# A change to a kernel

A Trainium2 kernel in raw Bass. Each change is traced through the code before it is run; then its result is given, and at the end why.

## The inputs

From the reference program:

~~~python
D_MODEL = 1024
BATCH = 1
SEQ = 256
DEPTH = 2
GRID_W = 64
CTX_LEN = 256
D_MIX = 1024
HEAD_DIM = 64
EPS = 1e-6
A_GROUPS = 4
A_WIDTH = A_GROUPS * HEAD_DIM
CHUNK = 128
B_HEADS = 8
B_KV_HEADS = 2
B_GROUP = B_HEADS // B_KV_HEADS
B_WIDTH = B_HEADS * HEAD_DIM
B_KV_WIDTH = B_KV_HEADS * HEAD_DIM
Q_BLOCK = 128
ATTN_SCALE = HEAD_DIM ** -0.5
ROPE_THETA = 10000.0
HALF_ROT = HEAD_DIM // 2
ROPE_FREQS = HALF_ROT // 2
C_HEADS = 4
C_WIDTH = C_HEADS * HEAD_DIM
M_CHUNK = 128
F_BIAS_LO = 3.0
F_BIAS_HI = 6.0
SPLIT_SIZES = (A_WIDTH, A_WIDTH, A_WIDTH,
               B_WIDTH, B_KV_WIDTH, B_KV_WIDTH, B_WIDTH,
               C_WIDTH, C_WIDTH, C_WIDTH, C_WIDTH, C_WIDTH, 4 * C_HEADS)
D_IN = 3 * A_WIDTH + 2 * B_WIDTH + 2 * B_KV_WIDTH + 5 * C_WIDTH + 4 * C_HEADS
N_MIXERS = 2
N_A_LAYERS = (DEPTH + 1) // 2
N_B_LAYERS = DEPTH // 2
ATTN_SCALE_2 = HEAD_DIM ** -0.5
A_DILATED = ((128, 1), (512, 4), (2048, 16))
A_N_GROUPS = 3
B_HEADS_2 = D_MODEL // HEAD_DIM
def setup_inputs(seed=0):
    out = dict(first_inputs(seed))
    for name, value in second_inputs(seed + 1).items():
        if name != "x":
            out[name + "_2"] = value
    return out
def setup_inputs(seed=0):
    import zlib
    import numpy as np
    out = dict(_drawn_inputs(seed))
    spreads = {}
    factors = {'b_ada': 4.506,
     'g_norm': 5.502,
     'b_s': 8.0,
     'g_q': 8.0,
     'g_k': 8.0,
     'g_head': 8.0,
     'norm_mix_2': 8.0,
     'norm_ffn_2': 4.813,
     'rel_bias_2': 4.696,
     'a_q_norm_2': 8.0,
     'a_k_norm_2': 8.0,
     'b_f_bias_2': 8.0,
     'b_q_norm_2': 8.0,
     'b_k_norm_2': 8.0,
     'router_group_b_2': 7.751,
     'router_expert_b_2': 8.0}
    for name, (base, spread) in spreads.items():
        noise = np.random.default_rng([zlib.crc32(name.encode()), seed]).standard_normal(out[name].shape)
        drawn = base * np.exp(spread * noise) if base else spread * noise
        out[name] = __import__('jax').numpy.asarray(drawn.astype(out[name].dtype))
    for name, factor in factors.items():
        out[name] = (out[name] * factor).astype(out[name].dtype)
    return out
~~~

## The kernel

This version passes the check below. Parts that the changes do not touch are left out, as marked.

~~~python
from contextlib import ExitStack
import numpy as np
import concourse.bass as bass
from concourse import mybir
F32 = mybir.dt.float32
F32R = mybir.dt.float32r
ALU = mybir.AluOpType
ACT = mybir.ActivationFunctionType
AX = mybir.AxisListType
D = 1024
KB = D // 128
T = 4
# ... lines 13 to 29 left out
MOE_UNITS = [(x, t) for x, (s, _) in enumerate(EXPERTS) for t in PLACES[s]]
MOE_ITEMS = [(0, 0), (0, 1)] + [it for x in range(1, N_EXP) for it in ((x, 0), (x, 1), (x - 1, 2))] + [(N_EXP - 1, 2)]
R_HOT, R_G16, R_LOGITS = 72, 192, 256
CHUNKS = [(3072, 3344), (1024, 1536), (512, 1024), (0, 512), (2048, 2560), (2560, 3072), (1536, 2048)]
CTX_LAST = [(3328, 3344), (1280, 1536), None, None, (2304, 2560), (2560, 2816), None]
VC, VCC, VC2, VG, VNM, VNF, VBS = 0, 8, 16, 24, 40, 56, 72
NVA = 80
K_ID, K_J, K_U, K_L, K_MU, K_ML, K_ONE, K_COS, K_SIN, K_W4, K_EPS, K_D1, K_D2, K_D3, K_H, K_SIDES, K_SUM = \
    0, 128, 256, 384, 512, 640, 768, 896, 1024, 1152, 1156, 1157, 1165, 1168, 1192, 1208, 1210
NK = 1230
# ... lines 40 to 47 stand in the diff
SIDE_CHUNK = (6, 5)
# ... lines 49 to 54 stand in the diff
        for half in range(2):
            items.append((kind, layer, lo, hi, half))
    for c in range(4):
        chunk("ada", 0, c * 512, c * 512 + 512)
    chunk("win", 0, *CHUNKS[0])
    for n in range(len(CHUNKS)):
        if n + 1 < len(CHUNKS):
            items.append(("win", 0, *CHUNKS[n + 1], 0))
        for kind, layer, c in MODS_BEHIND[0].get(n, ()):
            chunk(kind, layer, c * 512, c * 512 + 512)
        if n + 1 < len(CHUNKS):
            items.append(("win", 0, *CHUNKS[n + 1], 1))
    for c in MODS_DURING[0]:
# ... lines 68 to 73 stand in the diff
            chunk(kind, layer, c * 512, c * 512 + 512)
    for c in MODS_DURING[1]:
        chunk("ada2", 0, c * 512, c * 512 + 512)
    for n in range(2):
        chunk("wout", 1, n * 512, n * 512 + 512)
    for half in range(2):
        for g in range(3):
            for part in range(3):
                lo = g * 3072 + part * 1024 + half * 512
                chunk("awin", 0, lo, lo + 512)
            chunk("ada2", 1, (6 * half + g) * 512, (6 * half + g) * 512 + 512)
        for c in range(6 * half + 3, 6 * half + 6):
            chunk("ada2", 1, c * 512, c * 512 + 512)
    for half in range(2):
        for n in range(2):
            items.append(("awout", 0, n * 512, n * 512 + 512, half))
    items.append(("moe", 0))
    items.append(("bwf", 0))
    for c in range(6):
        chunk("bwin", 0, c * 512, c * 512 + 512)
    for half in range(2):
        for n in range(2):
            items.append(("bwout", 0, n * 512, n * 512 + 512, half))
    items.append(("moe", 1))
    return items
def build(nc, A, out):
    es = ExitStack()
    with es:
# ... lines 102 to 106 left out
        X = sb("X", T * D).rearrange("p (t d) -> p t d", t=T)
        xt_at = nc.sbuf_base
        assert xt_at == ring_at + 4 * (RING * SLOT + T * D)
        XT = sb("XT", KB * 512).rearrange("p (k n) -> p k n", k=KB)
# ... lines 111 to 127 left out
        GRf = sb("GR", 2 * D)
        GR = GRf.rearrange("p (s d) -> p s d", s=2)
        GF = GR[:, 1, :]
# ... lines 131 to 150 left out
        Ef = sb("E", 2 * 768)
        E = Ef.rearrange("p (a n) -> p a n", a=2)
# ... lines 153 to 160 left out
        WB = [split(f"WB_{i}", 2048, at).rearrange("p (c s n) -> p c s n", c=2, s=2)
              for i, at in enumerate((gr_at, pt_at + 4 * 1024))]
# ... lines 163 to 169 left out
        ps = es.enter_context(nc.psum_tensor("ps", [128, 4096], F32))[:, :]
        hankel = nc.dram_tensor("hankel", [2, 3, 48, HANKEL], F32).ap()
        def bank(b, lo=0, hi=512):
            return ps[:, b * 512 + lo:b * 512 + hi]
# ... lines 174 to 200 left out
        def S(name):
            if name not in sem:
                sem[name] = es.enter_context(nc.semaphore(name))
            return sem[name]
# ... lines 205 to 208 left out
        for name in ("const_in", "rows_in", "rows_late", "x_in", "oh_in", "chain_dve", "chain_act", "pe_freed", "dve_freed",
                     "vec_T", "vec_cols", "silu_e", "silu_done", "ada_sums", "ada_cols", "mods_done",
                     "sq_sum", "xs", "xs_T", "xt_act", "xt_dve", "proj", "evict", "a2d", "d2a", "p2d", "d2p",
                     "p2a", "a2p", "row_scores", "row_max", "row_sum", "row_log", "max_rows", "max_T", "shift_rows", "scores", "probs",
                     "pv", "o_used", "xs_hi", "xs_lo", "w0_hi", "w0_lo", "rounded", "gate_rows", "gate_rows_sb", "yT", "yT_act", "yT_dve", "outp", "out_first", "wo_hi", "wo_lo", "wo_lo_dve", "o_hi", "o_lo", "hk_ps", "hk_sb", "hk_out", "hk_in",
# ... lines 214 to 216 left out
                     "groups", "perm_T", "perm_T_sb", "px", "px_act", "px_dve", "lf_abs", "lf_ln", "lf", "cums", "cums_sb", "x_tile", "gained", "moe_y", "yg", "y_rows", "logits_T", "logits_sb",
# ... lines 218 to 222 left out
            def up(self, name, k=1):
                self.n[name] = self.n.get(name, 0) + k
                return self.n[name]
            def at(self, name):
                return self.n.get(name, 0)
        flat = []
        for it in items:
            flat += [it + item for item in MOE_ITEMS] if it[0] == "moe" else [it]
        index = {}
        for n, it in enumerate(flat):
            index[it] = n
# ... lines 234 to 238 left out
        for n, it in enumerate(flat):
            per_slot[n % RING] += 2 if it[0] == "moe" and it[3] < 2 else 1
            fills.append(per_slot[n % RING])
        def dma_item(sp, n):
# ... lines 243 to 247 left out
            else:
                kind, layer, lo, hi, half = it
                w = A[{"ada": "w_ada", "ada2": "w_ada_2", "win": "w_in", "wout": "w_out", "awin": "a_w_in_2",
# ... lines 251 to 254 left out
        released, units, outs, dve_items, ada_items, mixed = [], 0, 0, 0, 0, 0
        units_at = {}
        for n, it in enumerate(flat):
            kind = it[0]
            if kind == "ada":
                ada_items += 1
                released.append(("ada_used", ada_items))
                continue
            if kind == "ada2":
                dve_items += 1
                released.append(("dve_freed", dve_items))
                continue
            first = len(it) < 5 or it[4] == 0
            if kind == "win":
                if first:
                    units += T if it[1] == 0 or CTX_LAST[CHUNKS.index(it[2:4])] else 2
                    if it[1] == 0:
                        released.append(("win_used", 7 * CHUNKS.index(it[2:4]) + 4))
                        continue
            elif kind in ("awin", "bwin"):
# ... lines 275 to 277 left out
                mixed += 1
                released.append(("b_lo", 4 * mixed))
                continue
            elif kind == "bwf":
                units += 2
            elif kind == "wout":
                if first:
# ... lines 285 to 292 stand in the diff
                    released.append(("out_first", 1 + (kind == "bwout")))
                else:
                    outs += 3 if it[2] == 0 else 1
                    released.append(("outp", outs))
                continue
            else:
                released.append(("w_lo", 48 * it[1] + MOE_ITEMS.index(it[2:4]) + 1))
                continue
            released.append(("proj", units))
        def used(n):
            r = released[n]
            return [(S(name), value) for name, value in (r if isinstance(r, list) else [r])]
        ADA_ORDER = [(0, ch) for ch in range(4)] + [it[1:] for n in range(7) for it in MODS_BEHIND[0].get(n, ())]
        def ada_index(l, ch):
            return ADA_ORDER.index((l, ch))
# ... lines 308 to 313 left out
        def unit_moe(i, x, t):
            return 20 * i + MOE_UNITS.index((x, t)) + 1
# ... lines 316 to 323 left out
        PMT = GR[:, 1, 0:512].rearrange("p (n t j) -> p n t j", n=2, t=2)
# ... lines 325 to 327 left out
        def _(sp):
# ... lines 329 to 341 left out
            def late_rows():
# ... lines 343 to 351 left out
                for a, name in enumerate(("a_q_norm_2", "a_k_norm_2", "b_q_norm_2", "b_k_norm_2")):
# ... lines 353 to 357 left out
            while n < len(flat):
# ... lines 359 to 377 left out
                if part < 2:
                    d4 = slot(n).rearrange("p (k w n) -> p k w n", k=4, w=2)
                    for w, name in enumerate(("w_gate_2", "w_up_2")):
# ... lines 381 to 387 left out
            for t in LAT:
                sp.wait_ge(S("x_tile"), X_MOE[1] - 3 + t)
                sp.dma_start(out[0, (t - 2) * 128:(t - 1) * 128, :], X[:, t, :]).then_inc(S("out_done"), 16)
# ... lines 391 to 397 left out
        O = X[:, 0:2, :].rearrange("p t (k n) -> p (t k) n", n=256)
# ... lines 399 to 410 left out
        def out_block(kind, q):
            k, n = q // 2, q % 2
            it = index[(kind, 0, n * 512, n * 512 + 512, k // 4)]
# ... lines 414 to 424 left out
        def released_block(q):
            ch, k = q // 8, q % 8
            return ("b_used", 7 * ch + k + 1) if k < 7 else ("proj", mixer_units(ch))
        def mixer_units(ch):
            first = "awin" if ch < 18 else "bwin"
            at = [m for m, it in enumerate(flat) if it[0] == first][0]
            return units_at[at] + 2 * (ch if ch < 18 else ch - 18)
        def block_weights(kind, l, chunks, k, n):
            lo = chunks[n][1]
            it = index[(kind, l, lo, lo + 512, k // 4)]
            return slot(it)[:, 512 * (k % 4):512 * (k % 4) + 512], it
        rounded = split("rounded", 400, p_at + 4 * 12672)
        def win_block(q):
            lo, hi = CHUNKS[q // 8]
            w, k = hi - lo, q % 8
            it = index[("win", 0, lo, hi, k // 4)]
            cols = slice((k % 4) * w, (k % 4) * w + w)
            return it, slot(it)[:, cols], WH[:, q % 4, 0:w], WL[:, it % RING, cols]
        def win_block_used(q):
            return ("win_used", 7 * (q // 8) + q % 8 + 1) if q % 8 < 7 else ("proj", T * (q // 8 + 1))
        jrev = rounded[:, 0:128]
        ident_r, causal, both = rounded[:, 0:128], [rounded[:, 128:256], rounded[:, 256:384]], rounded[:, 384:400]
        PB = [Ef[:, 0:1024], PTf[:, 0:1024]]
        SHIFT1 = [split(f"SHIFT1_{n}", 512, p_at + 4 * (2 * n * D_IN + AV)) for n in range(2)]
        PB2 = Ef.rearrange("p (u i n) -> p u i n", u=2, i=2)
# ... lines 450 to 457 left out
        def row_steps(l):
            return [(g, t, a) for g, group in enumerate(GROUPS[l]) for t, a in max_steps(group)]
# ... lines 460 to 466 left out
        def forget_chunks():
            return [(kind, 1024 * a + 512 * h, (FQT[:, 4 * h:4 * h + 4, :], FKT[:, 4 * h:4 * h + 4, :],
                                                 FV[:, :, h, 64:1088].rearrange("p t (h n) -> p t h n", h=8)[:, :, :, 0:64])[a])
                    for a, kind in enumerate("qkv") for h in range(2)]
        def pool_block2(pool):
# ... lines 472 to 477 left out
            pool.wait_ge(S("x_tile"), X_BLOCK1)
# ... lines 479 to 493 left out
            pool.wait_ge(S("x_tile"), X_MOE[0])
# ... lines 495 to 499 left out
        def act_block2(act, c, link, norm, transposed_rows, evict, from_dve, rstd_small, exponentials, row_sums, row_logs, gate_rows_out, s_):
# ... lines 501 to 521 left out
            def qkv(item_kind, chunks, first, gain, beside=None):
# ... lines 523 to 530 left out
                def out(kind, dst, t):
                    if kind == "v":
                        evict(dst[:, t, :], lambda b: b)
                    else:
                        u = c.up("evict") - 1
                        act.wait_ge(S("proj"), u + 1)
                        s_.activation(PTf[:, 512 * t:512 * t + 512], bank(u % 4), ACT.Copy)
                        s_.activation(Ef[:, 512 * t:512 * t + 512], bank(u % 4), ACT.Square).then_inc(S("evict"), 1)
# ... lines 539 to 609 left out
            def moe(i):
                link(s_.activation(warm, eps, ACT.Sqrt))
                act.wait_ge(S("x_tile"), c.up("x_tile"))
# ... lines 613 to 618 left out
                act.wait_ge(S("x_tile"), c.up("x_tile"))
# ... lines 620 to 655 left out
                s_.activation(GR[:, 1, 0:512], bank(2), ACT.Copy).then_inc(S("perm_T_sb"), 1)
# ... lines 657 to 693 left out
        def dve_block2(dve, c, invert_rstd, link, to, tt, ts, from_act, from_pe, ada_ops, ada_cols, pending, mods, norm, row_max, split_max, columns_of, out_proj, v):
# ... lines 695 to 711 left out
            def qkv(item_kind, chunks, first, mod=None, beside={}):
                ops = iter(())
# ... lines 714 to 717 left out
                for n in range(len(chunks) + 1):
                    if before in ("q", "k"):
                        for t in range(2):
                            dve.wait_ge(S("evict"), c.up("evict"))
# ... lines 722 to 731 left out
                    if mod and n % 3 == 2:
                        ops = ada_ops("ada2", 1, mod[n // 3])
# ... lines 734 to 764 left out
            def moe(i):
# ... lines 766 to 855 left out
                def sorted_tokens(half):
                    for k in range(4 * half + 1, 4 * half + 4, 2):
                        dve.wait_ge(S("px"), 8 * i + k + 1)
                        v.tensor_scalar(XT[:, k, 0:256], bank(k, 0, 256), A2[:, i, 1, k:k + 1], M2[:, i, 24 + k:25 + k],
                                        ALU.mult, ALU.add).then_inc(S("px_dve"), 1)
# ... lines 861 to 884 left out
                def gated(place, n):
                    cols = slice(512 * n, 512 * n + 512)
                    tt(YG[:, place, cols], bank(4 + 2 * place + n), GR[:, 0, cols], ALU.mult).then_inc(S("yg"), 1)
# ... lines 888 to 921 left out
                    to("x_tile", ins)
# ... lines 923 to 940 left out
            def dilated_attention(half):
                chunks = range(6 * half + 3, 6 * half + 6)
                ops = (op for ch in chunks for op in ada_ops("ada2", 1, ch))
# ... lines 944 to 989 left out
                dve.wait_ge(S("ada_cols"), c.at("ada") + 3)
# ... lines 991 to 1042 left out
            dve.wait_ge(S("evict"), c.up("evict", 2))
# ... lines 1044 to 1061 left out
        def pe_block2(pe, c, mm, tp, keep_warm, ada, norm_by_tile, unit, project, from_dve, head, max_rows_transposed, row_bank, gate_rows, out_proj, gate_sets):
# ... lines 1063 to 1067 left out
            def qkv(item_kind, chunks, first, x, mod=False, beside={}):
# ... lines 1069 to 1073 left out
                for n in range(len(chunks)):
                    us = [c.up("proj") - 1 for _ in range(2)]
                    pe.wait_ge(S("evict"), us[1] - 3)
                    for k in range(8):
# ... lines 1078 to 1082 left out
                        for t in range(2):
                            ins = passes(bank(us[t] % 4), lambda s: tokens[n][t][:, s, k],
                                         lambda s: b[:, s], k == 0, k == 7)
                            if k == 7:
                                ins.then_inc(S("proj"), 1)
# ... lines 1088 to 1104 left out
                pe.wait_ge(S("evict"), c.at("proj"))
                pe.wait_ge(S("a2p"), c.at("a2p"))
            def out_part(kind, g_col, pairs_ready):
# ... lines 1108 to 1125 left out
                for u, t, n in us:
                    products(u, t, n, range(4, 8)).then_inc(S("outp"), 1)
            def moe(i):
                complete = c.up("x_tile", 2)
# ... lines 1130 to 1134 left out
                pe.wait_ge(S("x_tile"), complete - 1)
                transposes(2, range(4, KB))
                mm(bank(7, 64, 84), ones, C_E[i], start=True, stop=True)
                pe.wait_ge(S("x_tile"), complete)
# ... lines 1139 to 1283 left out
            def dilated_attention(half):
# ... lines 1285 to 1307 left out
                def scores_of(u):
# ... lines 1309 to 1312 left out
                    blocks = ((0, 256, 0, 0), (256, 384, 1, 128)) if g == 0 else ((0, 128, 0, 0), (128, 256, 1, 128))
# ... lines 1314 to 1492 left out
        def _(pool):
# ... lines 1494 to 1520 left out
            for l in range(2):
                tiles = slice(0, T) if l == 0 else slice(2, T)
                for half, w in enumerate((CQ, CV)):
                    pool.wait_ge(S("bz_tanh"), 2 * l + half + 1)
                    e, x = P[:, tiles, w:w + 256], P[:, tiles, BZ + 256 * half:BZ + 256 * half + 256]
                    nc.gpsimd.tensor_scalar(e, e, 0.5, 0.5, ALU.mult, ALU.add).then_inc(S("chain_pool"), 1)
# ... lines 1527 to 1537 left out
        def _(act):
            c = Count()
            s_ = nc.scalar
            def link(ins):
                ins.then_inc(S("chain_act"), 1)
                act.wait_ge(S("chain_act"), c.up("chain_act"))
# ... lines 1544 to 1580 left out
            def normalized_rows(tiles):
                roots_ready()
                for t in tiles:
                    act.wait_ge(S("x_tile"), c.up("x_tile"))
# ... lines 1585 to 1590 left out
            def twice_normalized_rows():
                roots_ready()
                for t in LAT:
                    y = XS[:, t - 2, :]
                    act.wait_ge(S("x_tile"), c.up("x_tile"))
                    s_.activation(XS[:, t, :], X[:, t, :], ACT.Square, accum_out=ss[:, t:t + 1]).then_inc(S("a2d"), 1)
# ... lines 1597 to 1636 left out
            def evict(dst, src):
                u = c.up("evict") - 1
                act.wait_ge(S("proj"), u + 1)
                s_.activation(dst, src(bank(u % 4)), ACT.Copy).then_inc(S("evict"), 1)
# ... lines 1641 to 1713 left out
            def block1(l):
# ... lines 1715 to 1735 left out
                act.wait_ge(S("evict"), c.at("evict"))
# ... lines 1737 to 1761 left out
        def _(dve):
            c = Count()
            v = nc.vector
            def link(ins):
                ins.then_inc(S("chain_dve"), 1)
                dve.wait_ge(S("chain_dve"), c.up("chain_dve"))
            def to(name, ins):
                ins.then_inc(S(name), 1)
                dve.wait_ge(S(name), c.up(name))
            def tt(out_, a, b, op):
                return v.tensor_tensor(out_, a, b, op)
# ... lines 1773 to 1793 left out
            pending = []
            def ada_ops(kind, l, ch):
                a_ = c.up("ada_dve")
                assert kind == "ada2"
                sides = ((0, 16),)
                for half in range(2):
                    n = index[(kind, l, ch * 512, ch * 512 + 512, half)]
                    item_ready(dve, n)
                    w = slot(n).rearrange("p (k n) -> p k n", k=4)
                    for kk in range(4):
                        k = half * 4 + kk
                        for s, col in sides:
                            o, sc = acc[:, a_ % 2, a_ // 2 % 2, :], silu_c[:, col + k:col + k + 1]
                            if k == 0:
                                ins = v.tensor_scalar(o, w[:, kk, :], sc, None, ALU.mult)
                            else:
                                ins = v.scalar_tensor_tensor(o, w[:, kk, :], sc, o, ALU.mult, ALU.add)
                            if (kk, s) != (3, len(sides) - 1):
                                link(ins)
                                yield
                    to("dve_freed", ins)
                    yield
            def ada(kind, l, ch):
                for _ in ada_ops(kind, l, ch):
                    pass
                ada_cols()
                a = c.up("ada") - 1
                pending.append((kind, l, ch, a, bank(6 + a % 2, 0, 8)))
            def ada_cols():
                if pending:
                    kind, l, ch, a, b = pending.pop()
                    dve.wait_ge(S("ada_cols"), a + 1)
                    src = b.rearrange("p (s j) -> p s j", s=2)
                    if kind == "ada":
                        link(tt(M1[:, l, :, 4 * ch:4 * ch + 4], src,
                                rows(VB[:, l * 24 + 4 * ch:l * 24 + 4 * ch + 4], 2), ALU.add))
                    else:
                        link(tt(M2[:, l, 4 * ch:4 * ch + 4], src[:, 0, :],
                                VD[:, l * 48 + 4 * ch:l * 48 + 4 * ch + 4], ALU.add))
# ... lines 1833 to 1842 left out
            def mods(kind, l):
# ... lines 1844 to 1850 left out
                else:
                    for s, (at, col) in enumerate(((VNM, 8), (VNF, 32))):
                        ins = v.scalar_tensor_tensor(A2[:, l, s, :], M2[:, l, col:col + 8], 1.0,
                                                     VA[:, at + 8 * l:at + 8 * l + 8], ALU.add, ALU.mult)
# ... lines 1855 to 1857 left out
            def invert_rstd(tiles):
                r_ = rstd[:, tiles[0]:tiles[-1] + 1]
                from_act()
                to("d2a", v.reciprocal(r_, r_))
# ... lines 1862 to 1864 left out
            def transposed_block(k, tiles, scale, shift, dst=None):
                dve.wait_ge(S("xs_T"), c.up("xs_T", 2))
                for s in ((0, 1) if len(tiles) == 4 else (0,)):
                    lo, hi = (256, 512) if s == 0 else (0, 256)
                    ins = v.tensor_scalar(XT[:, k, lo:hi] if dst is None else dst[:, k, :], bank(k, lo, hi), scale(s)[:, k:k + 1],
                                          shift(s)[:, k:k + 1], ALU.mult, ALU.add)
# ... lines 1871 to 1893 left out
            def gelu_part(tiles):
                n = len(tiles)
                x = P[:, tiles[0]:tiles[0] + n, 0:512]
                e = Ef[:, 0:n * 512].rearrange("p (t n) -> p t n", t=n)
# ... lines 1898 to 1903 left out
            def qk_norm(l):
                for t in range(T):
                    h0 = 0 if (l == 0 or t >= 2) else 8
                    x = P[:, t, BQ + 64 * h0:BV]
                    e = Ef[:, 64 * h0:640]
                    link(tt(e, x, x, ALU.mult))
                    link(v.reduce_sum(hs[:, 10 * t + h0:10 * t + 10], e.rearrange("p (h d) -> p h d", d=HD), AX.X))
# ... lines 1911 to 1913 left out
                for t in range(T):
# ... lines 1915 to 1921 left out
                    if t >= 2:
                        cos = K[:, K_COS + 64 * (t - 2):K_COS + 64 * (t - 1)]
                        sin = K[:, K_SIN + 64 * (t - 2):K_SIN + 64 * (t - 1)]
                        e1 = Ef[:, 0:640].rearrange("p (h d) -> p h d", d=HD)
# ... lines 1926 to 1931 left out
                        link(tt(x, e1, PTf[:, 0:640].rearrange("p (h d) -> p h d", d=HD), ALU.add))
# ... lines 1933 to 1936 left out
            def gates(l):
                g = gtmp.rearrange("p (t n) -> p t n", t=T)
                link(tt(g, P[:, :, CG:CG + 16], rows(BG[:, l, :], T), ALU.add))
# ... lines 1940 to 1948 left out
            def layer_norm_v(L):
# ... lines 1950 to 1952 left out
                for t in range(n):
                    link(v.reduce_sum(m[:, t], x[:, t], AX.X))
                link(ts(lnm[:, 0:4 * n], lnm[:, 0:4 * n], 1.0 / HD))
                for t in range(n):
                    link(tt(x[:, t], x[:, t], bc(m[:, t], HD), ALU.subtract))
                    e = Ef[:, 0:256].rearrange("p (g d) -> p g d", g=4)
                    link(tt(e, x[:, t], x[:, t], ALU.mult))
                    ins = v.reduce_sum(s[:, t], e, AX.X)
# ... lines 1961 to 1967 left out
            def post(l, ci, L):
                if ci == 0:
                    gates(l)
                    silu_part(CZ, CZ + 256, L, Ef)
                elif ci == 2:
                    qk_norm(l)
                elif ci == 3:
                    silu_part(AZ, AZ + 256, L, Ef)
# ... lines 1976 to 1979 left out
                elif ci == 5:
# ... lines 1981 to 1984 left out
                    silu_part(CO, CO + 256, L, Ef, sigmoid=True)
            def row_max(o, bank_, x):
# ... lines 1987 to 1989 left out
                for n, src in enumerate(parts):
                    ins = v.tensor_reduce(o[n], src, AX.X, ALU.max, negate=True)
# ... lines 1992 to 2000 left out
            def columns_of(kind, l, ch, b):
                pending.append((kind, l, ch, c.up("ada") - 1, b))
                ada_cols()
            def attention_block1(l, gate_exponents):
                groups, chunks, steps = GROUPS[l], MODS_DURING[l], row_steps(l)
                ops = (op for ch in chunks for op in ada_ops("ada2", 0, ch))
# ... lines 2007 to 2035 left out
                for g, (_, blocks, _) in enumerate(groups):
                    for kb in range(blocks):
                        if 8 + u < len(steps):
                            step(8 + u)
                        next(ops, None)
                        if u == 4 and len(steps) > 8:
                            columns_of("ada2", 0, chunks[0], bank(5, 0, 8))
# ... lines 2043 to 2052 left out
                        next(ops, None)
                        u += 1
                c.up("scores", u)
                finals(len(groups) - 1)
                for _ in ops:
                    pass
                for ch in chunks[done:]:
# ... lines 2060 to 2076 stand in the diff
                    dve.wait_ge(S("gf_in"), 16)
                to("gained", tt(y, X[:, t, :], GF, ALU.mult))
                from_act()
                to("d2a", ts(NM[:, t:t + 1], ss[:, t:t + 1], EPS / D, EPS * EPS))
                from_act()
                to("d2a", v.reciprocal(rstd[:, t:t + 1], rstd[:, t:t + 1]))
                from_act()
                link(v.reciprocal(rstd[:, t - 2:t - 1], rstd[:, t - 2:t - 1]))
                link(ts(X[:, t, :], y, rstd[:, t - 2:t - 1]))
            def block1(l):
                def sums_and_gated_values(L):
# ... lines 2088 to 2093 left out
                    to("d2p", v.tensor_copy(Ef[:, 0:512], bank(5)))
                    from_pe()
                    to("d2p", v.reduce_max(zmax, bank(4, 64, 192)[0:32, :], AX.X))
                    from_pe()
                    for g in range(4):
                        src = ps[:, 2560 + 64 * n * g:2560 + 64 * n * (g + 1)].rearrange("p (t d) -> p t d", t=n)
                        u = P[:, L[0]:L[0] + n, AU + 64 * g:AU + 64 * g + 64]
                        link(v.scalar_tensor_tensor(u, src, VA[:, VBS + 4 * l + g:VBS + 4 * l + g + 1], u,
                                                    ALU.add, ALU.mult))
# ... lines 2103 to 2112 left out
                for k, (lo, hi) in enumerate(CHUNKS):
                    for kind, layer, ch in MODS_BEHIND[l].get(k, ()) if l == 1 else ():
                        ada(kind, layer, ch)
                    units = 4 if (l == 0 or CTX_LAST[k]) else 2
                    if k == 6 and l == 1:
                        ada_cols()
                        to("d2p", v.memset(gtmp[:, 0:1], 0.0))
                    before = [[it[1:] for it in MODS_BEHIND[0].get(k - n, ())] if l == 0 else [] for n in (1, 2)]
                    for it in before[0]:
                        ada_copy(*it)
                    dve.wait_ge(S("evict"), c.up("evict", units))
                    if before[1]:
                        ada_sums(3 + k, before[1])
                    if k == 6 and l == 0:
                        mods("ada", 1)
# ... lines 2128 to 2138 left out
                for q in range(8):
                    if q % 4 >= 2 or l == 0:
# ... lines 2141 to 2143 left out
                        to("d2p", tt(z4, src, rows(mask[q // 4], 4), ALU.add))
                        link(v.reduce_max(MX[:, 4 * q:4 * q + 4], z4, AX.X))
                def gate_exponents():
# ... lines 2147 to 2149 left out
                    for j in range(4):
                        link(tt(t3[:, :, j, :], m3[:, :, j, :], z3[:, :, j, :], ALU.max))
                        link(tt(m3[:, :, j + 1, :], t3[:, :, j, :], b3[:, :, j, :], ALU.add))
# ... lines 2153 to 2158 left out
                    link(tt(expm, BB[:, 0:32], MT, ALU.add))
# ... lines 2160 to 2162 left out
                if l == 1:
                    mods("ada2", 0)
# ... lines 2165 to 2189 left out
                c.up("evict", 14)
# ... lines 2191 to 2193 left out
            def head_sums(l, tiles):
                x3 = P[:, 0 if l == 0 else 2:T, CQ:CK]
                for t in tiles:
# ... lines 2197 to 2199 left out
                    link(v.reduce_sum(hs[:, 4 * t:4 * t + 4], e, AX.X))
            def states(l):
# ... lines 2202 to 2207 left out
                for j in (1, 2):
                    link(tt(STATES[j + 1], STATES[j], bc(decay2[:, j - 1], 65), ALU.mult))
                    ins = tt(STATES[j + 1], STATES[j + 1], products_of_keys(j), ALU.add)
# ... lines 2211 to 2213 left out
            def mlstm(l):
# ... lines 2215 to 2229 left out
                def normalized(n):
# ... lines 2231 to 2235 left out
                    to("num_used", tt(e, e, num, ALU.add) if j else v.tensor_copy(e, num))
# ... lines 2237 to 2243 left out
                    else:
                        link(tt(e[:, :, 0:64], e[:, :, 0:64], bc(dn, 64), ALU.mult))
                        link(tt(h, h, e[:, :, 0:64], ALU.add))
# ... lines 2247 to 2265 left out
            invert_rstd(range(T))
# ... lines 2267 to 2270 left out
            mods("ada", 0)
            block1(0)
            block1(1)
            dve_block2(dve, c, invert_rstd, link, to, tt, ts, from_act, from_pe, ada_ops, ada_cols, pending, mods, norm, row_max, split_max, columns_of, out_proj, v)
        @block.tensor
        def _(pe):
# ... lines 2277 to 2290 left out
            def ada(sides, to=None):
                a, n = c.up("ada") - 1, c.up("ada_dve")
                pe.wait_ge(S("dve_freed"), 2 * n)
                to = bank(6 + a % 2, 0, 8) if to is None else to
                for s in range(sides):
                    for j in range(4):
                        ins = mm(to[:, 4 * s + j:4 * s + j + 1], acc[:, n % 2, n // 2 % 2, 128 * j:128 * j + 128],
                                 ones[:, 0:1], start=True, stop=True)
                ins.then_inc(S("ada_cols"), 1)
            def ada_rows(l, ch):
                a = ada_index(l, ch)
                for half in range(2):
                    n = index[("ada", l, 512 * ch, 512 * ch + 512, half)]
# ... lines 2304 to 2320 left out
            def norm(tiles, blocks=range(KB)):
                for k in blocks:
# ... lines 2323 to 2332 left out
            def norm_by_tile(tiles, before_sum=0, before_last=0, before_chunks=0):
                complete = c.up("x_tile", len(tiles))
                last = 128 * tiles[-1]
                def warm_blocks(blocks):
                    for k in blocks:
                        keep_warm(1, k, 128, last)
                def transposes(t, blocks):
                    for k in blocks:
# ... lines 2341 to 2347 left out
                pe.wait_ge(S("x_tile"), complete)
# ... lines 2349 to 2358 left out
            def unit(fill):
                u = c.up("proj") - 1
                if u >= 4:
                    pe.wait_ge(S("evict"), u - 3)
                fill(bank(u % 4)).then_inc(S("proj"), 1)
            def project(b, t, its, lo, hi, width, kk=4, lhs=lambda kb, t: XT[:, kb, 128 * t:128 * t + 128], blocks=range(KB)):
                for half, n in enumerate(its):
                    item_ready(pe, n)
                    w = slot(n)[:, 0:kk * width].rearrange("p (k n) -> p k n", k=kk)
                    for k in range(kk):
                        if half * kk + k not in blocks:
                            continue
                        ins = mm(b[:, 0:hi - lo], lhs(half * kk + k, t), w[:, k, lo:hi],
                                 start=(half == 0 and k == 0), stop=(half == len(its) - 1 and k == kk - 1))
                return ins
            def project_split(n, behind):
                w = CHUNKS[n][1] - CHUNKS[n][0]
                us = [c.up("proj") - 1 for _ in range(T)]
                for k in range(KB):
# ... lines 2378 to 2382 left out
                    for t in range(T):
                        if k == 0 and us[t] >= 4:
                            pe.wait_ge(S("evict"), us[t] - 3)
# ... lines 2386 to 2389 left out
                        if k == KB - 1:
                            ins.then_inc(S("proj"), 1)
                    if k < KB - 1:
                        ins.then_inc(S("win_used"), 1)
                    if n == SIDE_CHUNK[0] and k in (1, 3, 5):
                        behind[k // 2]()
# ... lines 2396 to 2412 left out
            def attention_block1(l):
                groups, chunks = GROUPS[l], MODS_DURING[l]
                units = [(g, kb) for g, (_, blocks, _) in enumerate(groups) for kb in range(blocks)]
                steps = row_steps(l)
                def step(n):
                    g, t, a = steps[n]
                    t0, blocks, kv = groups[g]
                    b = row_bank(n, 8, True)
                    for t in (0, 1) if t is None else (t,):
                        for i in range(2):
                            o = bank(b + i) if blocks == 4 else bank(b + i, 256 * t, 256 * t + 256)
                            ins = mm(o, QT[head(i), 2 * kv + a, 128 * (t0 + t):128 * (t0 + t) + 128],
                                     KT[head(i), kv, 0:128 * blocks], start=True, stop=True)
# ... lines 2426 to 2438 left out
                def values(u):
                    g, kb = units[u]
                    _, blocks, kv = groups[g]
# ... lines 2442 to 2444 left out
                    for i in range(2):
                        ins = mm(bank(4)[head(i), :], P[:, kb, BV + 64 * kv:BV + 64 * kv + 64], PB[u % 2][:, 512 * i:512 * i + 512],
                                 start=(kb == 0), stop=(kb == blocks - 1))
# ... lines 2448 to 2459 left out
                for u, (g, kb) in enumerate(units):
# ... lines 2461 to 2468 left out
                    if u == 4 and len(steps) > 8:
                        ada(1, bank(5, 0, 8))
# ... lines 2471 to 2477 left out
                for _ in chunks[1 if len(steps) > 8 else 0:]:
                    ada(1)
            def gate_rows(cols):
                for s, col in enumerate(cols):
                    for k in range(KB):
                        ins = mm(ps[:, 2048 + 1024 * s + 128 * k:2048 + 1024 * s + 128 * k + 128],
                                 col[:, k:k + 1].to_broadcast([128, 128]), ident, start=True, stop=True)
# ... lines 2485 to 2505 stand in the diff
                units, done = mlstm_units(l), 8 * l
                def tile_and_rows(n):
                    j, d = units[n]
                    t = tile_of(j, d)
                    return slice(128 * t, 128 * t + 128), t, 4 * d + j, d, j
                def queries_by_keys(n):
# ... lines 2512 to 2559 left out
                        numerators(n - 2)
                if l == 0:
                    keep_warm(1, 4)
            def block1(l):
                L = list(range(T)) if l == 0 else list(LAT)
                n = len(L)
                pe.wait_ge(S("mods_done"), l + 1)
# ... lines 2567 to 2572 stand in the diff
                    for d in range(2):
                        mm(bank(4, 16 * d, 16 * d + 16), tri[d], LF[:, 16 * d:16 * d + 16], start=True, stop=True)
                    mm(bank(4, 32, 64), ones, LF, start=True, stop=True).then_inc(S("p2d"), 1)
                    for g in range(4):
                        ins = tp(bank(5, 128 * g, 128 * g + 128), WS[:, l, g, :])
                    ins.then_inc(S("p2d"), 1)
                def columns_and_mixed_values():
                    from_dve(2)
                    tp(bank(4, 64, 192)[0:32, :], Z).then_inc(S("p2d"), 1)
                    for g in range(4):
                        ins = mm(ps[:, 2560 + 64 * n * g:2560 + 64 * n * (g + 1)].rearrange("p (t d) -> p t d", t=n),
                                 Ef[:, 128 * g:128 * g + 128], P[:, L[0]:L[0] + n, AV + 64 * g:AV + 64 * g + 64],
# ... lines 2585 to 2590 left out
                behind = (sums_and_groups, columns_and_mixed_values, largest)
                for k, (lo, hi) in enumerate(CHUNKS):
                    its = [index[("win", l, lo, hi, h)] for h in range(2)]
                    if l == 0:
                        project_split(k, behind)
                    for t in range(T) if l == 1 else ():
                        r = (lo, hi) if (l == 0 or t >= 2) else CTX_LAST[k]
                        if r:
                            unit(lambda b: project(b, t, its, r[0] - lo, r[1] - lo, hi - lo))
                        if k == SIDE_CHUNK[1] and t >= 1:
                            behind[t - 1]()
                    if l == 0:
                        if k > 1:
# ... lines 2604 to 2612 stand in the diff
                        from_dve()
                    for h in range(4):
                        ins = mm(bank((4, 7)[q % 2], 128 * h, 128 * h + 128),
                                 Z[:, 4 * q + h:4 * q + h + 1].to_broadcast([128, 128]), ident, start=True, stop=True)
                    ins.then_inc(S("p2d"), 1)
                z_rows = list(enumerate(q for q in range(8) if q % 4 >= 2 or l == 0))
# ... lines 2619 to 2636 left out
                if l == 0:
                    pe.wait_ge(S("evict"), c.at("proj"))
                    keep_warm(1, 0)
                from_dve(2)
                pe.wait_ge(S("evict"), c.at("proj"))
# ... lines 2642 to 2680 left out
            pe_block2(pe, c, mm, tp, keep_warm, ada, norm_by_tile, unit, project, from_dve, head, max_rows_transposed, row_bank, gate_rows, out_proj, gate_sets)
def constants():
# ... lines 2683 to 2694 left out
        for half, at in ((0, s // 64), (1, s % 64)):
# ... lines 2696 to 2708 left out
    for i in (0, 64):
        for j in range(8):
            k[i + j, K_D1 + j] = k[i + 8 + j, K_D1 + j] = 1
        for block, t in enumerate((0, 1, 1)):
# ... lines 2713 to 2716 left out
    for g, (window, dil) in enumerate(DILATION):
# ... lines 2718 to 2740 left out
~~~

## The check

Each version is built for the chip and then run in the instruction-level simulator with its race detector on. The run must end, and the outputs must be finite and agree with the reference within bounds. A version can fail by a data race, a semaphore race, a deadlock, NaN or inf, wrong values, a read of memory that it has not written, or a refusal by the build. The simulator fills memory that was never written with NaN and refuses most reads of bytes that still belong to an earlier tile.

## Change 1, to the kernel above

~~~diff
--- before.py
+++ after.py
@@ -40,8 +40,9 @@
 HANKEL = 384
 DILATION = ((128, 1), (512, 4), (2048, 16))
 MODS_BEHIND = ({0: (('ada', 0, 4), ('ada', 0, 5)), 1: (('ada', 1, 0),), 2: (('ada', 1, 1), ('ada', 1, 2)), 3: (('ada', 1, 3),), 4: (('ada', 1, 4), ('ada', 1, 5))},
-               {0: (('ada2', 0, 3),), 1: (('ada2', 0, 4),), 2: (('ada2', 0, 5),), 3: (('ada2', 0, 6),), 4: (('ada2', 0, 7),), 5: (('ada2', 0, 8),), 6: (('ada2', 0, 9),)})
+               {n: (('ada2', 0, 5 + n),) for n in range(5)})
 MODS_DURING = ((0, 1, 2), (10, 11))
+MODS_OUT = (3, 4)
 GROUPS = ([(2, 4, 0), (2, 4, 1), (0, 2, 0), (0, 2, 1)], [(2, 4, 0), (2, 4, 1)])
 UNITS_BLOCK1 = 20
 OUTPUTS_BLOCK1 = 6
@@ -49,6 +50,8 @@
 def max_steps(group):
     t0, blocks, _ = group
     return [(t, a) for t in range(2) for a in range(2)] if blocks == 4 else [(None, a) for a in range(2)]
+def output_order(tiles):
+    return [(t, n) for n in range(2) for t in tiles] if len(tiles) == T else [(t, n) for t in tiles for n in range(2)]
 def ring_items():
     items = []
     def chunk(kind, layer, lo, hi):
@@ -68,6 +71,8 @@
         chunk("ada2", 0, c * 512, c * 512 + 512)
     for n in range(2):
         chunk("wout", 0, n * 512, n * 512 + 512)
+    for c in MODS_OUT:
+        chunk("ada2", 0, c * 512, c * 512 + 512)
     for n, (lo, hi) in enumerate(CHUNKS):
         chunk("win", 1, lo, hi)
         for kind, layer, c in MODS_BEHIND[1].get(n, ()):
@@ -285,8 +290,7 @@
                     if it[2] == 0:
                         units += 14
                     outs += T if it[1] == 0 else 2
-                tiles = T if it[1] == 0 else 2
-                released.append(("outp", outs + tiles - 1 if it[2] == 0 else outs))
+                released.append(("outp", outs + 1 if it[1:3] == (1, 0) else outs))
                 continue
             elif kind in ("awout", "bwout"):
                 if first:
@@ -2060,17 +2064,28 @@
                     columns_of("ada2", 0, ch, bank(6 + c.at("ada") % 2, 0, 8))
             def out_proj(tiles, side, behind=None):
                 dve.wait_ge(S("gate_rows_sb"), c.up("gate_rows_sb", len(set(side(t) for t in tiles))))
-                for t in tiles:
-                    for n in range(2):
-                        u = c.up("outp") - 1
-                        dve.wait_ge(S("outp"), u + 1)
-                        x = X[:, t, n * 512:n * 512 + 512]
-                        to("outp_used", tt(Ef[:, 0:512], bank((u + 2) % 4), GR[:, side(t), n * 512:n * 512 + 512], ALU.mult))
-                        ins = tt(x, x, Ef[:, 0:512], ALU.add)
-                        if n == 0:
-                            link(ins)
-                    to("x_tile", ins)
-                    (behind or (lambda t: invert_rstd([t])))(t)
+                ops = (ada_ops("ada2", 0, ch) for ch in MODS_OUT)
+                for i, (t, n) in enumerate(output_order(tiles)):
+                    if len(tiles) == T:
+                        if i in (0, 5):
+                            chunk_ops = next(ops)
+                        for _ in range(0 if i in (4, 7) else 2 if i < 4 else 4):
+                            next(chunk_ops, None)
+                        if i in (3, 6):
+                            a = c.up("ada") - 1
+                            pending.append(("ada2", 0, MODS_OUT[i // 4], a, bank(6 + a % 2, 0, 8)))
+                        if i in (5, 7):
+                            ada_cols()
+                    u = c.up("outp") - 1
+                    dve.wait_ge(S("outp"), u + 1)
+                    x = X[:, t, n * 512:n * 512 + 512]
+                    to("outp_used", tt(Ef[:, 0:512], bank((u + 2) % 4), GR[:, side(t), n * 512:n * 512 + 512], ALU.mult))
+                    ins = tt(x, x, Ef[:, 0:512], ALU.add)
+                    if n == 0:
+                        link(ins)
+                    else:
+                        to("x_tile", ins)
+                        (behind or (lambda t: invert_rstd([t])))(t)
             def twice_inverted(t):
                 y = XS[:, t - 2, :]
                 if t == LAT[0]:
@@ -2485,21 +2500,22 @@
                     ins.then_inc(S("gate_rows"), 1)
             def out_proj(kind, l, tiles, lhs, last_blocks=None):
                 pe.wait_ge(S("evict"), c.at("proj"))
-                for t in tiles:
-                    for n in range(2):
-                        its = [index[(kind, l, n * 512, n * 512 + 512, h)] for h in range(2)]
-                        u = c.up("outp") - 1
-                        if u - outp0[0] >= 4:
-                            pe.wait_ge(S("outp_used"), u - 3)
-                        b = bank((u + 2) % 4)
-                        if last_blocks and u == outp0[0]:
-                            project(b, t, its, 0, 512, 512, lhs=lhs, blocks=range(6))
-                            last_blocks()
-                            pe.wait_ge(S("evict"), c.at("proj"))
-                            ins = project(b, t, its, 0, 512, 512, lhs=lhs, blocks=range(6, 8))
-                        else:
-                            ins = project(b, t, its, 0, 512, 512, lhs=lhs)
-                        ins.then_inc(S("outp"), 1)
+                for i, (t, n) in enumerate(output_order(tiles)):
+                    its = [index[(kind, l, n * 512, n * 512 + 512, h)] for h in range(2)]
+                    u = c.up("outp") - 1
+                    if u - outp0[0] >= 4:
+                        pe.wait_ge(S("outp_used"), u - 3)
+                    b = bank((u + 2) % 4)
+                    if last_blocks and u == outp0[0]:
+                        project(b, t, its, 0, 512, 512, lhs=lhs, blocks=range(6))
+                        last_blocks()
+                        pe.wait_ge(S("evict"), c.at("proj"))
+                        ins = project(b, t, its, 0, 512, 512, lhs=lhs, blocks=range(6, 8))
+                    else:
+                        ins = project(b, t, its, 0, 512, 512, lhs=lhs)
+                    ins.then_inc(S("outp"), 1)
+                    if len(tiles) == T and i in (4, 6):
+                        ada(1)
                 outp0[0] = c.at("outp")
             outp0, gate_sets = [0], [0]
             def mlstm(l):
@@ -2567,6 +2583,7 @@
                 if l == 0:
                     norm(range(T), range(6, KB))
                 else:
+                    pe.wait_ge(S("outp_used"), c.at("outp"))
                     norm_by_tile(range(T), before_last=5, before_chunks=3)
                 def sums_and_groups():
                     from_dve()
@@ -2604,9 +2621,7 @@
                             ada_row_cols([it[1:] for it in MODS_BEHIND[0][k - 2]])
                         for it in MODS_BEHIND[0].get(k, ()):
                             ada_rows(*it[1:])
-                    if l == 1 and k > 0:
-                        ada(1)
-                    if l == 1 and k == 6:
+                    if l == 1 and k - 1 in MODS_BEHIND[1]:
                         ada(1)
                 def rows_of_z(n_, q):
                     if n_ >= 2:
~~~

### Trace

1. Hunks in order.
- `MODS_BEHIND[1]` becomes chunks 5 to 9 behind k = 0 to 4. `MODS_OUT = (3, 4)` is new.
- `output_order` gives n-major order for four tiles and t-major order otherwise.
- `ring_items` puts ada2 chunks 3 and 4 after layer 0's `wout`.
- The release count of `wout` items on `outp` changes.
- DVE `out_proj` takes the new order and interleaves `ada_ops`, `pending` and `ada_cols` (`acc`, banks 6 and 7, `dve_freed`, `ada_cols`).
- PE `out_proj` takes the new order and calls `ada(1)` after i = 4 and i = 6.
- PE `block1(1)` gains a wait on `outp_used`.
- PE `block1` calls `ada(1)` when `k - 1 in MODS_BEHIND[1]`.

2. Is every chunk still produced once and in one order? The ring has 0,1,2 (`MODS_DURING[0]`), then 3,4, then 5..9, then 10,11. DVE consumes them in the same order, so `released.append(("dve_freed", dve_items))` counts correctly. PE calls `ada` 3 times in attention, 2 in `out_proj`, 5 at k = 1..5, then 2. The old count was 3 + 7 + 2, so the total of 12 and the parity of `a % 2` afterwards are unchanged.

3. Release of `wout`. For l = 0, lo = 0, `outs` is 4. The n-major order finishes n = 0 at the fourth unit, so releasing at `outp` 4 is exact, and lo = 512 is released at 8. For l = 1, lo = 0, `outs` is 10 and `it[1:3] == (1, 0)` gives 11. The t-major order (2,0),(2,1),(3,0),(3,1) makes units 9 to 12, and n = 0 is last used at 11. The last item gets 12. All four agree with the readers.

4. Generator count on DVE. Each half yields after kk = 0, 1, 2 and after `to("dve_freed", ins)`, so a chunk has 8 yields. Trips i = 0..3 make 2 `next` calls each, which is 8, so chunk 3's second `dve_freed` is posted in trip 3. Then `if i in (3, 6)` appends `MODS_OUT[0]`. Trip 4 makes none. Trip 5 takes the second generator and makes 4; trip 6 makes 4, and `MODS_OUT[6 // 4]` is chunk 4. `ada_cols()` at i = 5 pops chunk 3, and at i = 7 pops chunk 4. `pending` never holds two entries here and ends empty.

5. Does the PE/DVE exchange close on itself? PE units 0..3 need no `outp_used`. Unit 4 needs 1, then `ada` needs chunk 3's `dve_freed`, which DVE posts in trip 3 before waiting for `outp` 4. DVE trip 5 waits for `ada_cols` from that call; PE has needed only `outp_used` 1 by then. Unit 6 needs 3, and `ada` needs chunk 4's increments, the last of which DVE posts in trip 6 before its wait for `outp` 7. DVE trip 7 waits for the second `ada_cols`. There is no cycle between these two engines.

6. Does the ring add a third edge? Number the items: `wout` lo = 0 is 0,1; lo = 512 is 2,3; chunk 3 is 4,5; chunk 4 is 6,7. A fill waits for the item `RING` earlier. Chunk 4's second half must be in SBUF before PE's `ada` at i = 6, hence before unit 7. If its slot held item 2 or 3, the fill would wait for `outp` 8, which follows that `ada`, and the run would hang. With `RING` of 6 or 7, item 7 follows item 1 or 0, released at `outp` 4, which PE reaches with no help from DVE. Larger rings reach back before `wout`. The value of `RING` is in left-out lines, so this edge cannot be decided here. The n-major order does free two slots early enough for chunk 3 even with four slots.

7. PSUM banks 6 and 7. Layer 0's `gate_rows` with two sides writes columns 2048 to 4095, which are banks 4 to 7, and the side-1 rows lie where `ada` now writes. Can PE's new write meet the read of those rows? DVE starts `out_proj` with `dve.wait_ge(S("gate_rows_sb"), ...)` for both sides, and only then runs chunk 3's operations. PE's `pe.wait_ge(S("dve_freed"), 2 * n)` therefore stands after the copies. Output units use banks `(u + 2) % 4`, that is 0 to 3. The two `ada` calls use alternate banks, so DVE's read of one does not meet PE's write of the other. The Trainium skill's PSUM page makes bank and quadrant the unit of collision between engines, and these pairs are apart or ordered.

8. `acc` has four places indexed by `n % 2` and `n // 2 % 2`. Taking n from 1, chunk 4 is n = 5 and reuses the place of n = 1, whose `ada_cols` DVE already waited for in attention via `columns_of`. Chunk 5 reuses chunk 1's place, likewise collected. Four-deep reuse holds.

9. Layer 1's transposes. `transposed_block` reads `bank(k, lo, hi)` for k = 0 to 7, so `norm_by_tile` writes all banks. With n-major order, tile 0 is complete at i = 4 while banks 1 to 3 may still hold unread n = 1 products. The new `pe.wait_ge(S("outp_used"), c.at("outp"))` waits for 8. DVE posts the eighth in trip 7, after `ada_cols()` there, and the `link` on the M2 add shows that read complete. Banks 0 to 3, 6 and 7 are covered.
Can the wait hang? DVE's trips 4 to 6 call `invert_rstd`, which waits on ACT for the square of tile t. ACT needs `x_tile` in the order 0,1,2,3, which DVE still gives. The middle of `normalized_rows` is left out; its printed lines wait for no transpose.

10. X and Ef. Trip i < 4 adds into `X[:, t, 0:512]` and links; trip i >= 4 adds the other half and then raises `x_tile`. `to("outp_used", ...)` waits for the write of Ef before the add reads it, and the add is waited for before the next write. ACT reads tile t only after both halves. ACT's read of tile 0 overlaps writes of tiles 1 to 3 only.

11. `block1(1)`. DVE calls `ada` for k = 0..4. At k = 1 it waits for chunk 5's columns, made by PE after its k = 1 units, which need ACT's evictions. Chunk 9, made at PE's k = 5, is collected by `ada_cols()` at k = 6, before the d2p signal that hands bank 7 to `rows_of_z`. `mods("ada2", 0)` needs columns 8..15 and 32..39, chunks 2, 3, 8 and 9, all popped by then.

12. Weighing. Counts, releases, PSUM hand-offs and buffer reuse close on printed lines. The riskiest new access is PE's `ada` into banks 6 and 7 during the output projection, closed by `dve.wait_ge(S("gate_rows_sb"), ...)` followed by the `dve_freed` wait. The remaining risk is a hang if the ring has fewer than six slots, which no printed line shows. The forecast is that the version passes, with a deadlock as the alternative.

Verdict before the run: it passes the check (chance of passing: 77 in 100).

### Result

The version passed the check. It also gave the right result on a Trainium2 chip.

## Why change 1 passed

A near version failed with a data race:

~~~text
PsumBankConflict: PSUM bank conflict (core 0): PE WRITE(ps) and the earlier DVE READ(ps) both use PSUM bank 7, partitions 0-31, and nothing orders them: the earlier instruction is DVE instruction #376 and engine PE is only synchronized with DVE instructions through #375.
Prior Instruction I-4392 : DVE TensorTensor wait:S[ada_cols]>=4 out=[dt.float32@M2_set+12:[[96, 128], [1, 4]]] in=[dt.float32@ps_set+3584:[[4096, 128], [1, 4]], dt.float32@VD_set+12:[[96, 128], [1, 4]]] op=AluOpType.add  update:S[chain_dve]++1
[cut]
~~~

From that version to this one:

~~~diff
--- before.py
+++ after.py
@@ -2070,11 +2070,11 @@
                         if i in (0, 5):
                             chunk_ops = next(ops)
-                        if i < 4 or i > 4:
-                            for _ in range(2 if i < 4 else 3):
-                                next(chunk_ops, None)
-                        if i in (3, 7):
-                            ada_cols()
+                        for _ in range(0 if i in (4, 7) else 2 if i < 4 else 4):
+                            next(chunk_ops, None)
+                        if i in (3, 6):
                             a = c.up("ada") - 1
                             pending.append(("ada2", 0, MODS_OUT[i // 4], a, bank(6 + a % 2, 0, 8)))
+                        if i in (5, 7):
+                            ada_cols()
                     u = c.up("outp") - 1
                     dve.wait_ge(S("outp"), u + 1)
@@ -2515,5 +2515,5 @@
                         ins = project(b, t, its, 0, 512, 512, lhs=lhs)
                     ins.then_inc(S("outp"), 1)
-                    if len(tiles) == T and i in (4, 7):
+                    if len(tiles) == T and i in (4, 6):
                         ada(1)
                 outp0[0] = c.at("outp")
@@ -2584,4 +2584,5 @@
                     norm(range(T), range(6, KB))
                 else:
+                    pe.wait_ge(S("outp_used"), c.at("outp"))
                     norm_by_tile(range(T), before_last=5, before_chunks=3)
                 def sums_and_groups():
~~~

The easiest place to break is the hand-over of banks 6 and 7 from the `ada2` columns to layer 1's normalization. With `bank(6 + a % 2, 0, 8)`, chunk 3 (a = 3) is in bank 7 and chunk 4 (a = 4) in bank 6.

The near version popped chunk 3 only at i = 7. That trip first finished chunk 4's operations, whose last one posts `dve_freed`, and then ran `ada_cols()`. PE's `ada(1)` needs only that `dve_freed`, so PE could go on while DVE still read bank 7. The message shows this read: `S[ada_cols]>=4`, `M2_set+12`, DVE #376, with PE synchronized only through #375. #375 is likely the `dve_freed` operation, and the PE write likely a transpose of `norm_by_tile`; the message names neither.

In this version chunk 3 is popped at i = 5, before the `dve_freed` of trip 6 that PE's second `ada` waits for. Chunk 4 is popped at i = 7, before the eighth `outp_used`. The `link` on the M2 add makes DVE wait for that read, and `pe.wait_ge(S("outp_used"), c.at("outp"))` holds PE until 8. The rule, from the PSUM page and the message, is that accesses by two engines to one bank and quadrant must be ordered.

The trace in hindsight. The forecast was right. Step 9 decided it: it saw that the new `outp_used` wait, with `ada_cols()` and its `link` before the last post, covers banks 6 and 7. Step 4's count of eight yields holds.

Step 9 is false in "banks 1 to 3 may still hold unread n = 1 products". Units 5, 6 and 7 use `bank((u + 2) % 4)`, that is banks 3, 0 and 1; bank 2 held unit 4, read before tile 0's `x_tile`.

Step 6 left `RING` open, in left-out lines; the pass settles that no hang arises. Step 7 relied on the unprinted producer of `gate_rows_sb`, and step 9 on the left-out middles of `norm_by_tile` and `normalized_rows`.

To carry over. When work is interleaved into a phase that borrows PSUM banks, check that each late read of a borrowed bank completes before the exact increment the next writer waits for; an increment posted just before the read does not order it.
